# A change to a kernel

A Trainium2 kernel in raw Bass for eight cores. Each change is traced through the code before it is run; then its result is given, and at the end why.

## The reference

~~~python
import jax, jax.numpy as jnp
from jax import lax
import numpy as np
D_MODEL = 1024
BATCH = 8
SEQ = 4096
DEPTH = 2
N_EVEN = (DEPTH + 1) // 2
N_ODD = DEPTH // 2
EPS = 1e-6
A_WIDTH = D_MODEL // 2
CONV_WIDTH = 3
B_WIDTH = D_MODEL // 2
HG_HEADS = 4
HG_DK = B_WIDTH // HG_HEADS
HG_DV = B_WIDTH // HG_HEADS
HG_CHUNK = 64
IN0_SIZES = (A_WIDTH, A_WIDTH, A_WIDTH, B_WIDTH, B_WIDTH, B_WIDTH, B_WIDTH)
IN0_COLS = sum(IN0_SIZES)
IN0_SPLITS = tuple(int(s) for s in np.cumsum(IN0_SIZES)[:-1])
GM_WIDTH = D_MODEL
GM_GROUPS = 4
GM_CHUNK = 128
D_FF = 4 * D_MODEL
kernel_name = "hybrid_conv_hgrn2_gmlp_adaln"
def rmsnorm(x, g):
    xf = x.astype(jnp.float32)
    inv = lax.rsqrt(jnp.mean(xf * xf, axis=-1, keepdims=True) + EPS)
    return (xf * inv).astype(x.dtype) * g
def layernorm(x, g, b):
    xf = x.astype(jnp.float32)
    mu = jnp.mean(xf, axis=-1, keepdims=True)
    xc = xf - mu
    inv = lax.rsqrt(jnp.mean(xc * xc, axis=-1, keepdims=True) + EPS)
    return (xc * inv).astype(x.dtype) * g + b
def ada_modulation(c, w, b):
    m = jnp.einsum('bd,de->be', jax.nn.silu(c), w) + b
    return jnp.split(m[:, None, :], 6, axis=-1)
def short_conv_mixer(gate_b, gate_c, h, w_conv, b_conv):
    z = gate_c * h
    s = z.shape[1]
    zp = jnp.pad(z, ((0, 0), (CONV_WIDTH - 1, 0), (0, 0)))
    conv = b_conv
    for tap in range(CONV_WIDTH):
        conv = conv + zp[:, tap:tap + s, :] * w_conv[tap]
    return gate_b * conv
def hgrn2_mixer(q, f_logit, i, g, lower_bound, gain):
    f32 = jnp.float32
    bsz, s, _ = q.shape
    n_chunks = s // HG_CHUNK
    lb = lower_bound.astype(f32)
    f = lb + (1.0 - lb) * jax.nn.sigmoid(f_logit.astype(f32))
    log_f = jnp.log(f)
    k = 1.0 - f
    def to_chunks(t, d):
        return t.reshape(bsz, n_chunks, HG_CHUNK, HG_HEADS, d).transpose(1, 0, 3, 2, 4)
    qc = to_chunks(q.astype(f32), HG_DK)
    kc = to_chunks(k, HG_DK)
    lfc = to_chunks(log_f, HG_DK)
    vc = to_chunks(i.astype(f32), HG_DV)
    causal = jnp.tril(jnp.ones((HG_CHUNK, HG_CHUNK), dtype=bool))[:, :, None]
    def step(state, inp):
        qb, kb, lfb, vb = inp
        cum = jnp.cumsum(lfb, axis=2)
        o_inter = jnp.einsum('bhck,bhkv->bhcv', qb * jnp.exp(cum), state)
        diff = cum[:, :, :, None, :] - cum[:, :, None, :, :]
        decay = jnp.exp(jnp.where(causal, diff, -jnp.inf))
        scores = jnp.einsum('bhtk,bhtsk,bhsk->bhts', qb, decay, kb)
        o_intra = jnp.einsum('bhts,bhsv->bhtv', scores, vb)
        last = cum[:, :, -1:, :]
        k_dec = kb * jnp.exp(last - cum)
        new_state = (jnp.exp(last[:, :, 0, :])[..., None] * state
                     + jnp.einsum('bhck,bhcv->bhkv', k_dec, vb))
        return new_state, o_inter + o_intra
    s0 = jnp.zeros((bsz, HG_HEADS, HG_DK, HG_DV), f32)
    _, o = lax.scan(step, s0, (qc, kc, lfc, vc))
    o = o.transpose(1, 0, 3, 2, 4).reshape(bsz, s, HG_HEADS, HG_DV)
    o = o * lax.rsqrt(jnp.mean(o * o, axis=-1, keepdims=True) + EPS)
    o = o.reshape(bsz, s, HG_HEADS * HG_DV) * gain.astype(f32) * jax.nn.silu(g.astype(f32))
    return o.astype(q.dtype)
def spatial_gating_mixer(z, ln_g, ln_b, w_s, b_s):
    u, v = jnp.split(z, 2, axis=-1)
    v = layernorm(v, ln_g, ln_b)
    bsz, s, e = v.shape
    vc = v.reshape(bsz, s // GM_CHUNK, GM_CHUNK, GM_GROUPS, e // GM_GROUPS)
    mask = jnp.tril(jnp.ones((GM_CHUNK, GM_CHUNK), dtype=w_s.dtype))
    w = w_s * mask
    mixed = jnp.einsum('gts,bnsgd->bntgd', w, vc) + b_s.T[None, None, :, :, None]
    return u * mixed.reshape(bsz, s, e)
def setup_inputs(seed: int = 0) -> dict:
    key = jax.random.key(seed)
    ks = jax.random.split(key, 24)
    nrm = jax.random.normal
    D = D_MODEL
    inp = {}
    inp["x"] = nrm(ks[0], (BATCH, SEQ, D), jnp.float32)
    inp["c"] = nrm(ks[1], (BATCH, D), jnp.float32)
    inp["ada_w"] = nrm(ks[2], (DEPTH, D, 6 * D), jnp.float32) * D ** -0.5
    inp["ada_b"] = nrm(ks[3], (DEPTH, 6 * D), jnp.float32) * 0.02
    inp["norm_mix_g"] = 1.0 + 0.02 * nrm(ks[4], (DEPTH, D), jnp.float32)
    inp["norm_ffn_g"] = 1.0 + 0.02 * nrm(ks[5], (DEPTH, D), jnp.float32)
    inp["w_in0"] = nrm(ks[6], (N_EVEN, D, IN0_COLS), jnp.float32) * D ** -0.5
    inp["conv_w"] = nrm(ks[7], (N_EVEN, CONV_WIDTH, A_WIDTH), jnp.float32) * CONV_WIDTH ** -0.5
    inp["conv_b"] = 0.02 * nrm(ks[8], (N_EVEN, A_WIDTH), jnp.float32)
    inp["hg_lb"] = 0.5 * nrm(ks[9], (DEPTH + 1, B_WIDTH), jnp.float32)
    inp["hg_gain"] = 1.0 + 0.02 * nrm(ks[10], (N_EVEN, B_WIDTH), jnp.float32)
    inp["w_out0"] = nrm(ks[11], (N_EVEN, A_WIDTH + B_WIDTH, D), jnp.float32) * (A_WIDTH + B_WIDTH) ** -0.5
    inp["w_in1"] = nrm(ks[12], (N_ODD, D, 2 * GM_WIDTH), jnp.float32) * D ** -0.5
    inp["b_in1"] = 0.02 * nrm(ks[13], (N_ODD, 2 * GM_WIDTH), jnp.float32)
    inp["gm_ln_g"] = 1.0 + 0.02 * nrm(ks[14], (N_ODD, GM_WIDTH), jnp.float32)
    inp["gm_ln_b"] = 0.02 * nrm(ks[15], (N_ODD, GM_WIDTH), jnp.float32)
    inp["gm_ws"] = nrm(ks[16], (N_ODD, GM_GROUPS, GM_CHUNK, GM_CHUNK), jnp.float32) * GM_CHUNK ** -0.5
    inp["gm_bs"] = 1.0 + 0.02 * nrm(ks[17], (N_ODD, GM_GROUPS, GM_CHUNK), jnp.float32)
    inp["w_out1"] = nrm(ks[18], (N_ODD, GM_WIDTH, D), jnp.float32) * GM_WIDTH ** -0.5
    inp["w_ff1"] = nrm(ks[19], (DEPTH, D, D_FF), jnp.float32) * D ** -0.5
    inp["w_ff2"] = nrm(ks[20], (DEPTH, D_FF, D), jnp.float32) * D_FF ** -0.5
    inp["final_g"] = 1.0 + 0.02 * nrm(ks[21], (D,), jnp.float32)
    return inp
def reference(x, c, ada_w, ada_b, norm_mix_g, norm_ffn_g, w_in0, conv_w, conv_b,
              hg_lb, hg_gain, w_out0, w_in1, b_in1, gm_ln_g, gm_ln_b, gm_ws, gm_bs,
              w_out1, w_ff1, w_ff2, final_g):
    lower_bounds = jnp.cumsum(jax.nn.softmax(hg_lb.astype(jnp.float32), axis=0), axis=0)
    for layer in range(DEPTH):
        sh1, sc1, g1, sh2, sc2, g2 = ada_modulation(c, ada_w[layer], ada_b[layer])
        h = rmsnorm(x, norm_mix_g[layer]) * (1.0 + sc1) + sh1
        j = layer // 2
        if layer % 2 == 0:
            p = jnp.einsum('bsd,de->bse', h, w_in0[j])
            a_b, a_c, a_h, b_q, b_f, b_i, b_g = jnp.split(p, IN0_SPLITS, axis=-1)
            y_a = short_conv_mixer(a_b, a_c, a_h, conv_w[j], conv_b[j])
            y_b = hgrn2_mixer(b_q, b_f, b_i, b_g, lower_bounds[layer], hg_gain[j])
            y = jnp.einsum('bse,ed->bsd', jnp.concatenate([y_a, y_b], axis=-1), w_out0[j])
        else:
            z = jax.nn.gelu(jnp.einsum('bsd,de->bse', h, w_in1[j]) + b_in1[j])
            y = spatial_gating_mixer(z, gm_ln_g[j], gm_ln_b[j], gm_ws[j], gm_bs[j])
            y = jnp.einsum('bse,ed->bsd', y, w_out1[j])
        x = x + g1 * y
        h = rmsnorm(x, norm_ffn_g[layer]) * (1.0 + sc2) + sh2
        hid = jnp.square(jax.nn.relu(jnp.einsum('bsd,df->bsf', h, w_ff1[layer])))
        x = x + g2 * jnp.einsum('bsf,fd->bsd', hid, w_ff2[layer])
    return rmsnorm(x, final_g)
~~~

## The kernel

This version passes the check below. Parts that the changes do not touch are left out, as marked.

~~~python
import contextlib
import numpy as np
import concourse.bass as bass
import concourse.mybir as mybir
from concourse.bass_utils import run_bass_kernel_spmd
F32 = mybir.dt.float32
BF16 = mybir.dt.bfloat16
AF = mybir.ActivationFunctionType
ALU = mybir.AluOpType
D = 1024
S = 4096
TT = 512
NT = S // TT
# ... lines 14 to 17 left out
V_NMG = 104
V_NFG = 120
V_CONVW = 136
# ... lines 21 to 23 left out
V_BIN1U = 168
V_FING = 176
V_LNG = 184
V_LNB = 192
NVEC = 256
R_BV = 0
R_LNB = 1024
R_BS = 2048
R_FG = 2560
NROW = 3584
C_ID = 0
C_MBD = 128
C_TRIL = 256
# ... lines 37 to 40 left out
T_GELU = "gelu_apprx_tanh_and_others"
# ... lines 42 to 44 left out
    def __init__(self, name, lo=-1, hi=-1):
# ... lines 46 to 48 left out
        self.lo = lo
# ... lines 50 to 57 left out
        self.last = None
class Op:
    __slots__ = ("i", "q", "fn", "cost", "dsem", "table", "nbytes", "preds", "succs", "npred", "key", "end", "tok",
                 "known", "ready")
class Prog:
# ... lines 63 to 69 left out
        self.key_shift = 0
    def dsem(self):
        d = DSem(self.stack.enter_context(self.nc.semaphore("d%d" % len(self.dsems))), len(self.dsems))
        self.dsems.append(d)
        return d
    def buf(self, name, lo, size):
        b = Buf(name, lo, lo + size)
        for o in self.ranged:
            if o.lo < b.hi and b.lo < o.hi:
                b.over.append(o)
                o.over.append(b)
        self.ranged.append(b)
        return b
    def op(self, q, fn, reads=(), writes=(), cost=0.1, dsem=None, table=None, nbytes=0, after=()):
        o = Op()
        o.i = len(self.ops)
# ... lines 86 to 91 stand in the diff
                if x.w is not None:
                    preds.add(x.w)
        for b in writes:
            if b.w is not None:
                preds.add(b.w)
            preds.update(b.r)
            for x in b.over:
                if x.w is not None:
                    preds.add(x.w)
                preds.update(x.r)
        if dsem is not None:
            if dsem.last is not None:
                preds.add(dsem.last)
            dsem.last = o.i
# ... lines 106 to 128 left out
    def schedule(self):
# ... lines 130 to 136 left out
        table = None
# ... lines 138 to 141 left out
        while left:
# ... lines 143 to 173 left out
            if o.dsem is not None:
# ... lines 175 to 198 left out
    def place_waits(self, glob, order):
# ... lines 200 to 204 left out
        for n, o in enumerate(glob):
# ... lines 206 to 208 left out
            for p in sorted(o.preds, key=lambda p: -pos[p]):
                po = ops[p]
                if po.q == "pe" and o.q == "pe" and po.dsem is None:
# ... lines 212 to 222 left out
            if o.dsem is None:
                count[o.q] += 1
                o.tok = (("q", o.q), count[o.q])
            else:
                o.dsem.count += 16
                o.tok = (("d", o.dsem.i), o.dsem.count)
            o.known = dict(k)
        self.q = {}
        for q in ENGINES:
            lst = []
            for kind, x in order[q]:
# ... lines 234 to 241 left out
                if x.dsem is None:
                    lst.append(("o", x.fn, self.sem[q], 1))
                else:
                    lst.append(("o", x.fn, x.dsem.h, 16))
            self.q[q] = lst
        for q in ENGINES:
            if count[q]:
                self.q["sp"].append(("w", self.sem[q], count[q]))
# ... lines 250 to 262 left out
SLOT = 8192
AR = 51680 * 4
KB = 1024
def build_program(ntiles=NT):
    nc = bass.Bass("TRN2", target_bir_lowering=False)
    dt = nc.dram_tensor
    x_d = dt("x", [8, 128, S], F32, kind="ExternalInput").ap()
    vecs_d = dt("vecs", [NVEC, 128], F32, kind="ExternalInput").ap()
    rows_d = dt("rows", [1, NROW], F32, kind="ExternalInput").ap()
# ... lines 272 to 279 left out
    gmws_d = dt("gm_ws", [4, 128, 128], F32, kind="ExternalInput").ap()
    out_d = dt("out", [8, 128, S], F32, kind="ExternalOutput").ap()
    xs_d = dt("xs", [8, 128, S], F32, kind="Internal").ap()
    with contextlib.ExitStack() as stack:
        P = Prog(nc, stack)
        sb = lambda name, shape, dtype: stack.enter_context(nc.sbuf_tensor("sb_" + name, shape, dtype))
# ... lines 286 to 288 left out
        onesD = sb("onesD", [128, 128], BF16)
# ... lines 290 to 297 left out
        ps = stack.enter_context(nc.psum_tensor("ps", [128, 8, 512], F32))
        psT = ps[:, 7, :].bitcast(BF16)
        bank = [Buf("bank%d" % i) for i in range(8)]
        ident = consts[:, C_ID:C_ID + 128]
        maskbd = consts[:, C_MBD:C_MBD + 128]
        tril = consts[:, C_TRIL:C_TRIL + 128]
        cmask = consts[:, C_CMASK:C_CMASK + 512]
        b_consts, b_vcol, b_small, b_sil, b_lb = Buf("consts"), Buf("vcol"), Buf("small"), Buf("sil"), Buf("lb")
        b_mod = [[Buf("mod%d_%d" % (l, g)) for g in range(6)] for l in range(2)]
        b_s1 = [[Buf("s1_%d_%d" % (l, w)) for w in range(2)] for l in range(2)]
        xsb = [[Buf("xs%d_%d" % (t, c)) for c in range(8)] for t in range(NT)]
# ... lines 309 to 323 left out
        class Region:
            def __init__(self, start, end=AR):
                self.o = int(start)
                self.end = int(end)
            def take(self, name, shape, dtype, nbuf=1):
                v, sz = view(self.o, shape, dtype)
                sz = (sz + 31) // 32 * 32
                per = sz // nbuf
                bufs = [P.buf("%s%d" % (name, i), self.o + i * per, per) for i in range(nbuf)]
                self.o += sz
                assert self.o <= self.end, (name, self.o, self.end)
                return v, bufs
        def mm(e, out, lhsT, rhs, start, stop, skip=False):
            return e.matmul(out, lhsT, rhs, start=start, stop=stop, skip_group_check=skip)
        def act(out, in_, func, reads, writes, cost=0.6, table=None, bias=None, scale=1.0):
            if bias is None:
                f = lambda e: e.activation(out=out, in_=in_, func=func, scale=scale)
            else:
                f = lambda e: e.activation(out=out, in_=in_, func=func, bias=bias, scale=scale)
            return P.op("act", f, reads, writes, cost, table=table)
        def tt(out, in0, in1, op, reads, writes, cost=0.68, q="dve"):
            return P.op(q, lambda e: e.tensor_tensor(out=out, in0=in0, in1=in1, op=op), reads, writes, cost)
        def stt(out, in0, scalar, in1, op0, op1, reads, writes, cost=0.75):
            return P.op("dve", lambda e: e.scalar_tensor_tensor(out=out, in0=in0, scalar=scalar, in1=in1, op0=op0,
                                                                op1=op1), reads, writes, cost)
        def ts(out, in0, s1, s2, op0, op1, reads, writes, cost=0.44):
            if s2 is None:
                f = lambda e: e.tensor_scalar(out=out, in0=in0, scalar1=s1, scalar2=None, op0=op0)
            else:
                f = lambda e: e.tensor_scalar(out=out, in0=in0, scalar1=s1, scalar2=s2, op0=op0, op1=op1)
            return P.op("dve", f, reads, writes, cost)
        def dma(q, out, in_, reads, writes, ds, nbytes, after=()):
            return P.op(q, lambda e: e.dma_start(out=out, in_=in_), reads, writes, 0.4, dsem=ds, nbytes=nbytes,
                        after=after)
        def memset(ap, val, writes, q="dve"):
            return P.op(q, lambda e: e.memset(ap, val), (), writes, 0.1)
        nmain = [0]
        mains = [[0, 1, 2]]
# ... lines 362 to 368 stand in the diff
                for k, (a, b) in enumerate(pairs):
                    ins = mm(e, ps[:, bk, :], a, b, start and k == 0, stop and k == n - 1)
                return ins
            return P.op("pe", f, reads, [bank[bk]], cost)
        def mod(l, grp, c):
            return modc[:, l * 48 + grp * 8 + c:l * 48 + grp * 8 + c + 1]
        def scol(l, which, c):
            o = l * 16 + which * 8 + c
            return s1c[:, o:o + 1]
        def vc(base, i):
            return vcol[:, base + i:base + i + 1]
        wslot = [P.buf("wslot%d" % k, k * SLOT, SLOT) for k in range(16)]
        wds = [P.dsem() for _ in range(16)]
# ... lines 382 to 386 left out
        def slot_view(k, kind):
            v, _ = view(k * SLOT, [128, SLOT // 2], BF16)
            return v.rearrange("p (a b) -> p a b", b=(512 if kind == "k" else D))
        def load_w(k, kind, src):
            pool_dma(slot_view(k, kind), src, [], [wslot[k]], wds[k], 2 << 20)
        w0v = win0_d.rearrange("(kc p) e -> p kc e", p=128)
        wo0v = wout0_d.rearrange("(kc p) e -> p kc e", p=128)
        w1v = win1_d.rearrange("(kc p) e -> p kc e", p=128)
        wo1v = wout1_d.rearrange("(kc p) e -> p kc e", p=128)
        d_c, d_v = P.dsem(), P.dsem()
# ... lines 397 to 421 left out
        def ada_piece(l, pc, ap, b, ds):
# ... lines 423 to 425 left out
            def f(e):
                ins = None
                for es in range(2):
                    for kc in range(8):
                        ins = mm(e, ps[:, bk, es:es + 1], ap[:, kc, es * 128:(es + 1) * 128], siluc[:, kc:kc + 1],
                                 kc == 0, kc == 7)
                return ins
# ... lines 433 to 437 left out
            if pc % 4 == 3 and grp in (1, 4):
                w = 0 if grp == 1 else 1
                base = (V_NMG if w == 0 else V_NFG) + l * 8
                o = l * 16 + w * 8
                stt(s1c[:, o:o + 8], modc[:, l * 48 + grp * 8:l * 48 + grp * 8 + 8], 1.0, vcol[:, base:base + 8],
                    ALU.add, ALU.mult, [b_mod[l][grp], b_vcol], [b_s1[l][w]], 0.15)
        RM = Region(72 * KB, 144 * KB)
        hT1, hTb1 = RM.take("hT1", [128, 8, TT], BF16, 8)
        vt1, vtb1 = RM.take("vt1", [128, 4, 512], BF16, 4)
        ycA1, ycAb1 = RM.take("ycA1", [128, 4, TT], BF16, 4)
        Sr, Srb = RM.take("Sr", [128, 14, 128], F32, 14)
# ... lines 449 to 454 stand in the diff
        Kb = [P.buf("K%d" % i, k0 + i * 3136, 3136) for i in range(2)]
        RM.o += 6336
        Q, Qb = RM.take("Q", [128, 4, TT], BF16, 4)
        scT, scTb = RM.take("scT", [128, 2, 512], BF16, 2)
        kdT, kdTb = RM.take("kdT", [128, 2, 512], BF16, 2)
        invo, (invob,) = RM.take("invo", [128, TT], F32)
        t1, (t1b,) = RM.take("t1", [128, TT], F32)
        RM = Region(144 * KB, 160 * KB)
        hT0, hTb0 = RM.take("hT0", [128, 8, TT], BF16, 8)
        vt0, vtb0 = RM.take("vt0", [128, 4, 512], BF16, 4)
        ycA0, ycAb0 = RM.take("ycA0", [128, 4, TT], BF16, 4)
        RM = Region(160 * KB, 176 * KB)
        xr, xrb = RM.take("xr", [128, 8, TT], F32, 8)
        RM = Region(176 * KB)
# ... lines 469 to 471 left out
        RM = Region(186.25 * KB)
        invB, (b_inv,) = RM.take("invB", [128, TT], F32)
        tmp, tmpb = RM.take("tmp", [128, 2, TT], F32, 2)
        ad1, (ad1b,) = RM.take("ad1", [128, 8, 256], BF16)
        ycB, ycBb = RM.take("ycB", [128, 4, TT], BF16, 4)
        osq, (osqb,) = RM.take("osq", [128, TT], BF16)
        hal, halb = RM.take("hal", [128, 4, 8], F32, 4)
        el, elb = RM.take("el", [128, 2, 8], F32, 2)
        hTs, hTbs = [hT0, hT1], [hTb0, hTb1]
        vts, vtbs = [vt0, vt1], [vtb0, vtb1]
        ycAs, ycAbs = [ycA0, ycA1], [ycAb0, ycAb1]
# ... lines 483 to 509 stand in the diff
                 invB, b_inv, tmp, tmpb)
        WV, WF, WQ, WG, WC, WH, WB, WO0, WO1 = range(9)
        win = {k: slot_view(k, "k") for k in range(9)}
        def m0_proj(t, slot, j):
            p = t % 2
            bk = next_main()
            w = win[slot]
            group8(bk, lambda k: w[:, k, j * 128:(j + 1) * 128], lambda k: hTs[p][:, k, :],
                   [wslot[slot]] + hTbs[p])
            return bk
        def m0_v(t, g):
            p = t % 2
            bk = next_main()
            w = win[WV]
            group8(bk, lambda k: hTs[p][:, k, g * 128:(g + 1) * 128], lambda k: w[:, k, :],
                   [wslot[WV]] + hTbs[p])
            act(vts[p][:, g, :], ps[:, bk, :], AF.Copy, [bank[bk]], [vtbs[p][g]])
        def m0_f(t, j):
            s = (j % 2) * 5
            bk = m0_proj(t, WF, j)
            act(G[:, s, :], ps[:, bk, :], AF.Tanh, [bank[bk]], [Gb[s]], table=T_SILU, scale=0.5)
        def m0_g(t, j):
            bk = m0_proj(t, WG, j)
            act(sg[:, j, :], ps[:, bk, :], AF.Silu, [bank[bk]], [sgb[j]], table=T_SILU)
        def c8(ap, t=64):
            return ap.rearrange("p (c t) -> p c t", t=t)
        def m0_gates(t, j):
# ... lines 537 to 565 left out
        def m0_unit(t, j):
# ... lines 567 to 619 left out
            for part in range(2):
                def fX(e, part=part):
                    ins = None
                    for c in range(part * 4, part * 4 + 4):
                        ins = mm(e, ps[:, BO, c * 64:(c + 1) * 64].rearrange("p (a t) -> p a t", t=32),
# ... lines 625 to 633 left out
        def m0_conv(t, j):
# ... lines 635 to 641 left out
            act(acc[:, r, :], zz[:, r, 2:TT + 2], AF.Identity, [zzb[r], b_vcol], [accb[r]], 0.75, bias=vc(V_CONVB, j),
                scale=vc(V_CONVW, 8 + j))
            act(hal[:, j, 0:2], zz[:, r, TT:TT + 2], AF.Copy, [zzb[r]], [halb[j]], 0.22)
            for tap in (1, 0):
                stt(acc[:, r, :], zz[:, r, tap:tap + TT], vc(V_CONVW, tap * 4 + j), acc[:, r, :], ALU.mult, ALU.add,
                    [zzb[r], accb[r], b_vcol], [accb[r]])
            bk = m0_proj(t, WB, j)
            tt(ycAs[p][:, j, :], ps[:, bk, :], acc[:, r, :], ALU.mult, [bank[bk], accb[r]], [ycAbs[p][j]])
# ... lines 650 to 656 stand in the diff
                       lambda k: ycAs[p][:, k, :] if k < 4 else ycB[:, k - 4, :],
                       [wslot[WO0 + c // 4]] + ycAbs[p] + ycBb)
                stt(xr[:, s, :], ps[:, bk, :], mod(0, 2, c), xr[:, s, :], ALU.mult, ALU.add,
# ... lines 660 to 711 stand in the diff
            R = Region(160 * KB)
            xa1, xab1 = R.take("fx1%d" % l, [128, 8, TT], F32, 8)
            xas, xabs = [xa0, xa1], [xab0, xab1]
            h, hb = R.take("fh%d" % l, [128, 8, TT], BF16, 8)
            rt, rtb = R.take("frt%d" % l, [128, 2, TT], BF16, 2)
            R = Region(186.25 * KB)
            inv, (invb_,) = R.take("finv%d" % l, [128, TT], F32)
            if final:
                tm, tmb = R.take("ftm%d" % l, [128, 1, TT], F32, 1)
                fiv, (fivb,) = R.take("ffiv%d" % l, [128, TT], F32)
                fsq, fsqb = R.take("fsq%d" % l, [128, 8, TT], BF16, 8)
            else:
# ... lines 724 to 730 stand in the diff
                xa, xab = xas[t % 2], xabs[t % 2]
                for q in range(4):
                    dma("sp", xa[:, 2 * q:2 * q + 2, :],
                        xs_d[2 * q:2 * q + 2, :, t * TT:(t + 1) * TT].rearrange("c p t -> p c t"),
                        xsb[t][2 * q:2 * q + 2], xab[2 * q:2 * q + 2], lsem[t % 2][q], 1 << 19)
            def norm_f(t):
                xa, xab = xas[t % 2], xabs[t % 2]
                for c in range(8):
# ... lines 739 to 743 left out
                for c in range(8):
                    tb = c % len(tmb)
                    tt(tm[:, tb, :], xa[:, c, :], inv, ALU.mult, [xab[c], invb_], [tmb[tb]])
                    act(h[:, c, :], tm[:, tb, :], AF.Identity, [tmb[tb], b_mod[l][3], b_s1[l][1]], [hb[c]], 0.75,
                        bias=mod(l, 3, c), scale=scol(l, 1, c))
            def ff1(t, half):
                for fl in range(16):
                    fc = half * 16 + fl
                    bk = next_main()
                    w = w1[fc // 4]
                    group8(bk, lambda k: w[:, k, (fc % 4) * 128:(fc % 4) * 128 + 128], lambda k: h[:, k, :],
                           [wslot[m1s[fc // 4]]] + hb)
                    r = fl % 2
                    act(rt[:, r, :], ps[:, bk, :], AF.Relu, [bank[bk]], [rtb[r]])
                    tt(hid[:, fl, :], rt[:, r, :], rt[:, r, :], ALU.mult, [rtb[r]], [hidb[fl]], 0.43)
            def ff2(t, half):
                xa, xab = xas[t % 2], xabs[t % 2]
                for c in range(8):
                    bk = next_main()
                    for part in range(2):
                        def lhs(k, part=part):
# ... lines 765 to 773 left out
            def store(t, dst, bufs):
                xa, xab = xas[t % 2], xabs[t % 2]
                for q in range(4):
                    dma("sp", dst[2 * q:2 * q + 2, :, t * TT:(t + 1) * TT].rearrange("c p t -> p c t"),
                        xa[:, 2 * q:2 * q + 2, :], xab[2 * q:2 * q + 2], bufs[2 * q:2 * q + 2],
                        ssem[t % 2][q], 1 << 19)
            def final_norm(t):
                xa, xab = xas[t % 2], xabs[t % 2]
                bk = next_main()
                group8(bk, lambda k: onesD[:], lambda k: fsq[:, k, :], [b_small] + fsqb)
                act(fiv, ps[:, bk, :], AF.Ln, [bank[bk], b_small], [fivb], 0.7, T_EXP, epsc[:, 0:1])
                act(fiv, fiv, AF.Exp, [fivb], [fivb], 0.6, T_EXP, scale=-0.5)
                for c in range(8):
# ... lines 787 to 832 stand in the diff
            onb, (onbb,) = R.take("onb", [128, 128], BF16)
            st6, st6b = R.take("st6", [128, 4, 16], F32, 4)
            mv, (mvb,) = R.take("mv", [128, 4, 2], F32)
            rs, (rsb,) = R.take("rs", [128, 4], F32)
            nb, (nbb,) = R.take("nb", [128, 4], F32)
            R = Region(186.25 * KB)
            invB, (b_inv,) = R.take("m1inv", [128, TT], F32)
# ... lines 840 to 923 stand in the diff
                           [wslot[4 + c // 4]] + ymb)
# ... lines 925 to 942 stand in the diff
            def _(e):
                P.emit("pe", e)
            @block.scalar
            def _(e):
                P.emit("act", e)
            @block.vector
            def _(e):
                P.emit("dve", e)
            @block.gpsimd
            def _(e):
                P.emit("pool", e)
            @block.sync
            def _(e):
# ... lines 956 to 1011 left out
~~~

## The check

Each version is built for the chip and then run in the instruction-level simulator with its race detector on. The run must end, and the outputs must be finite and agree with the reference within bounds. A version can fail by a data race, a semaphore race, a deadlock, NaN or inf, wrong values, a read of memory that it has not written, or a refusal by the build. The simulator fills memory that was never written with NaN and refuses most reads of bytes that still belong to an earlier tile. The race detector takes semaphore waits and drains, with what follows from them, as order. Queue order serves between TensorE's matmuls and transposes, except in the row-tile case below; on another engine it does not order a compute instruction's write after an earlier compute instruction's read, whatever the distance. It also counts as data races, when nothing orders them, two engines on one PSUM bank and 32-partition quadrant, reads included; two matmuls from different row tiles of one tiling mode into one bank and quadrant; and two Pool instructions in which different Q7 cores both read or both write the same 16 partitions, the cores being counted from each operand's start partition. A wait on an engine's compute instruction covers its earlier compute instructions. Most reads of SBUF or PSUM bytes last written under another tensor's name are refused, padding included.

## Change 1, to the kernel above

~~~diff
--- before.py
+++ after.py
@@ -86,6 +86,7 @@
         o.q, o.fn, o.cost, o.dsem, o.table, o.nbytes = q, fn, cost, dsem, table, nbytes
         preds = set(a.i for a in after if a is not None)
         for b in reads:
+            assert b.w is not None or b.lo < 0, b.name
             if b.w is not None:
                 preds.add(b.w)
             for x in b.over:
@@ -362,7 +363,7 @@
         def next_main():
             nmain[0] += 1
             return mains[0][nmain[0] % len(mains[0])]
-        def group8(bk, lhs, rhs, reads, n=8, start=True, stop=True, cost=1.8):
+        def group8(bk, lhs, rhs, reads, n=8, start=True, stop=True, cost=1.73):
             pairs = [(lhs(k), rhs(k)) for k in range(n)]
             def f(e):
                 ins = None
@@ -449,6 +450,7 @@
         Sc, Scb = RM.take("Sc", [128, 4, 128], F32, 4)
         Sb, Sbb = RM.take("Sb", [128, 16, 128], BF16, 16)
         sg, sgb = RM.take("sg", [128, 4, TT], BF16, 4)
+        G0 = RM.o
         G, Gb = RM.take("G", [128, 10, TT], F32, 10)
         k0 = RM.o
         Kf, _ = view(k0, [128, 3168], BF16)
@@ -483,27 +485,35 @@
         ad1s = P.dsem()
         xls = [P.dsem() for _ in range(8)]
         xss = [P.dsem() for _ in range(8)]
-        nx = [0]
-        def x_load(xr, xrb, src, sbufs, c, t):
-            s = nx[0] % len(xrb)
-            nx[0] += 1
+        nx = {}
+        def x_load(ring, src, sbufs, c, t):
+            xr, xrb, base = ring
+            n = nx.get(base, 0)
+            nx[base] = n + 1
+            s = base + n % 4
             dma("sp", xr[:, s, :], src[c, :, t * TT:(t + 1) * TT], sbufs, [xrb[s]], xls[s], 1 << 18)
             return s
-        def norm(l, which, t, src, sb_of, xr, xrb, h, hb, invB, b_inv, tmp, tmpb):
+        def norm_a(t, src, sb_of, xr, xrb, sq, sqb):
             for c in range(8):
-                s = x_load(xr, xrb, src, sb_of(t, c), c, t)
-                act(h[:, c, :], xr[:, s, :], AF.Square, [xrb[s]], [hb[c]])
+                s = x_load((xr, xrb, 0), src, sb_of(t, c), c, t)
+                act(sq[:, c, :], xr[:, s, :], AF.Square, [xrb[s]], [sqb[c]])
             bk = next_main()
-            group8(bk, lambda k: onesD[:], lambda k: h[:, k, :], [b_small] + hb)
+            group8(bk, lambda k: onesD[:], lambda k: sq[:, k, :], [b_small] + sqb)
+            return bk
+        def norm_inv(bk, invB, b_inv):
             act(invB, ps[:, bk, :], AF.Ln, [bank[bk], b_small], [b_inv], 0.7, T_EXP, epsc[:, 0:1])
             act(invB, invB, AF.Exp, [b_inv], [b_inv], 0.6, T_EXP, scale=-0.5)
+        def norm_b(l, which, t, src, sb_of, xr, xrb, h, hb, invB, b_inv, tmp, tmpb):
             sh = 0 if which == 0 else 3
             for c in range(8):
-                s = x_load(xr, xrb, src, sb_of(t, c), c, t)
+                s = x_load((xr, xrb, 0), src, sb_of(t, c), c, t)
                 tb = c % 2
                 tt(tmp[:, tb, :], xr[:, s, :], invB, ALU.mult, [xrb[s], b_inv], [tmpb[tb]])
                 act(h[:, c, :], tmp[:, tb, :], AF.Identity, [tmpb[tb], b_mod[l][sh], b_s1[l][which]], [hb[c]], 0.75,
                     bias=mod(l, sh, c), scale=scol(l, which, c))
+        def norm(l, which, t, src, sb_of, xr, xrb, h, hb, invB, b_inv, tmp, tmpb):
+            norm_inv(norm_a(t, src, sb_of, xr, xrb, h, hb), invB, b_inv)
+            norm_b(l, which, t, src, sb_of, xr, xrb, h, hb, invB, b_inv, tmp, tmpb)
         def m0_norm(t):
             p = t % 2
             norm(0, 0, t, x_d, lambda t, c: [], xr, xrb, hTs[p], hTbs[p],
@@ -650,7 +660,7 @@
         def m0_out(t):
             p = t % 2
             for c in range(8):
-                s = x_load(xr, xrb, x_d, [], c, t)
+                s = x_load((xr, xrb, 4), x_d, [], c, t)
                 bk = next_main()
                 w = win[WO0 + c // 4]
                 group8(bk, lambda k: w[:, k, (c % 4) * 128:(c % 4) * 128 + 128],
@@ -660,52 +670,58 @@
                     [bank[bk], xrb[s], b_mod[0][2]], [xrb[s]])
                 dma("sp", xs_d[c, :, t * TT:(t + 1) * TT], xr[:, s, :], [xrb[s]], [xsb[t][c]], xss[s], 1 << 18)
         for n in range(8):
-            v, _ = view(5 * SLOT + n * 4096, [128, 8, 256], BF16)
-            b = P.buf("ada0_%d" % n, 5 * SLOT + n * 4096, 4096)
+            v, _ = view(n * 4096, [128, 8, 256], BF16)
+            b = P.buf("ada0_%d" % n, n * 4096, 4096)
             ada_piece(0, n, v, b, P.dsem())
-        for k, ch in ((WF, 4), (WG, 6), (WV, 5), (WQ, 3), (WC, 1), (WH, 2), (WB, 0)):
+        xst = []
+        for t in range(2):
+            xv, xvb = Region(G0 if t == 0 else 7 * SLOT).take("x0_%d" % t, [128, 8, TT], F32, 8)
+            xst.append((xv, xvb))
+            for q in range(4):
+                dma("sp", xv[:, 2 * q:2 * q + 2, :], x_d[2 * q:2 * q + 2, :, t * TT:(t + 1) * TT].rearrange("c p t -> p c t"),
+                    [], xvb[2 * q:2 * q + 2], xls[t * 4 + q], 1 << 19)
+        for k, ch in ((WV, 5), (WC, 1), (WH, 2), (WB, 0), (WF, 4), (WG, 6), (WQ, 3)):
             load_w(k, "k", w0v[:, :, ch * 512:(ch + 1) * 512])
         memset(hal[:], 0.0, halb)
         memset(Sc[:], 0.0, Scb)
         memset(Kf, 0.0, Kb)
-        m0_norm(0)
+        for t in range(2):
+            xv, xvb = xst[t]
+            h, hb = hTs[t], hTbs[t]
+            for c in range(8):
+                act(h[:, c, :], xv[:, c, :], AF.Square, [xvb[c]], [hb[c]])
+            bk = next_main()
+            group8(bk, lambda k: onesD[:], lambda k: h[:, k, :], [b_small] + hb)
+            norm_inv(bk, invB, b_inv)
+            for c in range(8):
+                tt(xv[:, c, :], xv[:, c, :], invB, ALU.mult, [xvb[c], b_inv], [xvb[c]])
+                act(h[:, c, :], xv[:, c, :], AF.Identity, [xvb[c], b_mod[0][0], b_s1[0][0]], [hb[c]], 0.75,
+                    bias=mod(0, 0, c), scale=scol(0, 0, c))
         m0_ada = [8, 9, 10, 11] + list(range(12, 24))
+        for t in range(2):
+            for g in range(4):
+                m0_v(t, g)
+        for t in range(2):
+            for j in range(4):
+                m0_conv(t, j)
+        for n in m0_ada[:4]:
+            ada_piece(0, n, ad1, ad1b, ad1s)
         for k in range(2):
             load_w(WO0 + k, "k", wo0v[:, :, k * 512:(k + 1) * 512])
-        for n in m0_ada[:4]:
-            ada_piece(0, n, ad1, ad1b, ad1s)
-        for t in range(NT):
-            for pr in range(2):
-                j0, j1 = 2 * pr, 2 * pr + 1
-                m0_f(t, j0)
-                m0_f(t, j1)
-                m0_g(t, j0)
-                m0_g(t, j1)
-                m0_gates(t, j0)
-                m0_gates(t, j1)
-                if pr == 0:
-                    for g in range(4):
-                        m0_v(t, g)
-                m0_unit(t, j0)
-                m0_conv(t, j0)
-                if pr == 0 and t + 1 < NT:
-                    m0_norm(t + 1)
-                m0_unit(t, j1)
-                m0_conv(t, j1)
-                if t < 6:
-                    for n in m0_ada[4 + 2 * t + pr:5 + 2 * t + pr]:
-                        ada_piece(0, n, ad1, ad1b, ad1s)
-            m0_out(t)
+        def m0_pair(t, j):
+            for i in (j, j + 1):
+                m0_f(t, i)
+            for i in (j, j + 1):
+                m0_g(t, i)
+        def m0_step_ada(t, k):
+            if t < 6:
+                for n in m0_ada[4 + 2 * t + k:5 + 2 * t + k]:
+                    ada_piece(0, n, ad1, ad1b, ad1s)
         def ffn(l, final, m1s, m2s):
             w1 = [slot_view(k, "k") for k in m1s]
             w2 = [slot_view(k, "w") for k in m2s]
             v1 = wff1_d[l].rearrange("(kc p) e -> p kc e", p=128)
             v2 = wff2_d[l].rearrange("(fc p) d -> p fc d", p=128)
-            for half in range(2):
-                for i in range(half * 4, half * 4 + 4):
-                    load_w(m1s[i], "k", v1[:, :, i * 512:(i + 1) * 512])
-                for i in range(half * 4, half * 4 + 4):
-                    load_w(m2s[i], "w", v2[:, i * 4:(i + 1) * 4, :])
             ho, xo = (144, 128) if final else (128, 144)
             hid, hidb = Region(ho * KB).take("hid%d" % l, [128, 16, TT], BF16, 16)
             xa0, xab0 = Region(xo * KB).take("fx0%d" % l, [128, 8, TT], F32, 8)
@@ -724,7 +740,6 @@
                 tm, tmb = R.take("ftm%d" % l, [128, 2, TT], F32, 2)
                 adr = [R.take("fad%d_%d" % (l, i), [128, 8, 256], BF16) for i in range(2)]
                 ads = [P.dsem(), P.dsem()]
-            mains[0] = [0, 1, 2, 3, 4, 5, 6, 7]
             lsem = [[P.dsem() for _ in range(4)] for _ in range(2)]
             ssem = [[P.dsem() for _ in range(4)] for _ in range(2)]
             def load(t):
@@ -787,46 +802,56 @@
                     stt(xa[:, c, :], xa[:, c, :], vc(V_FING, c), fiv, ALU.mult, ALU.mult,
                         [xab[c], fivb, b_vcol], [xab[c]])
                 store(t, out_d, [Buf("o") for _ in range(8)])
-            load(0)
-            norm_f(0)
-            for t in range(NT):
-                if not final and 1 <= t <= 6:
-                    for n in range(4 * (t - 1), 4 * t):
-                        ada_piece(1, n, adr[n % 2][0], adr[n % 2][1][0], ads[n % 2])
-                if t + 1 < NT:
-                    load(t + 1)
-                ff1(t, 0)
-                ff2(t, 0)
-                ff1(t, 1)
-                if t + 1 < NT:
-                    norm_f(t + 1)
-                ff2(t, 1)
-                if final:
-                    final_norm(t)
-                else:
-                    store(t, xs_d, xsb[t])
-        ffn(0, False, [WV, WF, WG, WQ, WO0, WO1, 10, 11], [WC, WH, WB, 9, 12, 13, 14, 15])
+            def pre():
+                P.key_shift = -300
+                load(0)
+                norm_f(0)
+                P.key_shift = 0
+            def run(hook):
+                for half in range(2):
+                    for i in range(half * 4, half * 4 + 4):
+                        load_w(m1s[i], "k", v1[:, :, i * 512:(i + 1) * 512])
+                    for i in range(half * 4, half * 4 + 4):
+                        load_w(m2s[i], "w", v2[:, i * 4:(i + 1) * 4, :])
+                mains[0] = [0, 1, 2, 3, 4, 5, 6, 7]
+                for t in range(NT):
+                    if not final and 1 <= t <= 6:
+                        for n in range(4 * (t - 1), 4 * t):
+                            ada_piece(1, n, adr[n % 2][0], adr[n % 2][1][0], ads[n % 2])
+                    if t + 1 < NT:
+                        load(t + 1)
+                    ff1(t, 0)
+                    ff2(t, 0)
+                    ff1(t, 1)
+                    if t + 1 < NT:
+                        norm_f(t + 1)
+                    if t == NT - 1 and hook is not None:
+                        hook()
+                    ff2(t, 1)
+                    if final:
+                        final_norm(t)
+                    else:
+                        store(t, xs_d, xsb[t])
+            return pre, run
         def m1():
             l = 1
-            for i in (2, 3, 0, 1):
-                load_w((i + 2) % 4, "k", w1v[:, :, i * 512:(i + 1) * 512])
-            for i in range(2):
-                load_w(4 + i, "k", wo1v[:, :, i * 512:(i + 1) * 512])
             wi = [slot_view((k + 2) % 4, "k") for k in range(4)]
             wo = [slot_view(4 + k, "k") for k in range(2)]
-            mains[0] = [0, 1, 2, 3, 4, 5]
-            R = Region(96 * KB, 128 * KB)
+            R = Region(80 * KB, 88 * KB)
+            RB, RBb = R.take("RB", [128, 8, 128], F32, 8)
+            bsB, (bsb,) = R.take("bsB", [128, 512], F32)
+            ws, (wsb,) = R.take("ws", [128, 4, 128], F32)
+            R = Region(88 * KB, 128 * KB)
+            sq, sqb = R.take("m1sq", [128, 8, TT], BF16, 8)
             vn, vnb = R.take("vn", [128, 4, D], BF16, 4)
             uT, ub = R.take("u", [128, 8, TT], BF16, 8)
             ym, ymb = R.take("ym", [128, 8, TT], BF16, 8)
-            RB, RBb = R.take("RB", [128, 8, 128], F32, 8)
             R = Region(128 * KB)
             gv, gvb = R.take("gv", [128, 8, 512], F32, 8)
             xr, xrb = R.take("m1x", [128, 8, TT], F32, 8)
             h1, hb1 = R.take("m1h1", [128, 8, TT], BF16, 8)
             t1, t1b = R.take("m1t", [128, 2, TT], F32, 2)
-            bsB, (bsb,) = R.take("bsB", [128, 512], F32)
-            ws, (wsb,) = R.take("ws", [128, 4, 128], F32)
+            R = Region(176 * KB)
             h0, hb0 = R.take("m1h0", [128, 8, TT], BF16, 8)
             hs, hbs = [h0, h1], [hb0, hb1]
             wmT, (wmb,) = R.take("wmT", [128, 4, 128], BF16)
@@ -840,84 +865,64 @@
             tmp, tmpb = R.take("m1tmp", [128, 2, TT], F32, 2)
             bvB, (bvb,) = R.take("bvB", [128, D], F32)
             gp, gpb = R.take("gp", [128, 2, 512], F32, 2)
-            d1, d2, d3 = P.dsem(), P.dsem(), P.dsem()
-            dma("sp", bvB, rows_d[0:1, R_BV:R_BV + D].partition_broadcast(128), [], [bvb], d1, 1 << 19)
-            dma("sp", bsB, rows_d[0:1, R_BS:R_BS + 512].partition_broadcast(128), [], [bsb], d2, 1 << 18)
-            dma("sp", ws, gmws_d.rearrange("g t s -> t g s"), [], [wsb], d3, 1 << 18)
-            tt(ws, ws, tril.unsqueeze(1).to_broadcast([128, 4, 128]), ALU.mult, [wsb, b_consts], [wsb])
-            memset(onb, 1.0, [onbb])
-            bk0 = next_main()
-            def f(e):
-                ins = None
-                for g in range(4):
-                    ins = e.transpose(out=ps[:, bk0, g * 128:(g + 1) * 128], in_=ws[:, g, :], identity=ident)
-                return ins
-            P.op("pe", f, [wsb, b_consts], [bank[bk0]], 0.8)
-            act(wmT, ps[:, bk0, :].rearrange("p (g t) -> p g t", t=128), AF.Copy, [bank[bk0]], [wmb])
-            bk1 = next_main()
-            P.op("pe", lambda e: mm(e, ps[:, bk1, :], onb, wmT.rearrange("p g t -> p (g t)"), True, True),
-                 [onbb, wmb], [bank[bk1]], 0.25)
-            for ec in range(8):
-                g = ec // 2
-                stt(RB[:, ec, :], ps[:, bk1, g * 128:(g + 1) * 128], vc(V_LNB, ec), bsB[:, g * 128:(g + 1) * 128],
-                    ALU.mult, ALU.add, [bank[bk1], b_vcol, bsb], [RBb[ec]], 0.35)
-            def n1(t):
+            xb = lambda t, c: [xsb[t][c]]
+            nbk = {}
+            def n1a(t):
+                nbk[t] = norm_a(t, xs_d, xb, xr, xrb, sq, sqb)
+            def n1i(t):
+                norm_inv(nbk[t], invB, b_inv)
+            def n1b(t):
+                norm_b(1, 0, t, xs_d, xb, xr, xrb, hs[t % 2], hbs[t % 2], invB, b_inv, tmp, tmpb)
+            def v_mm(t, k):
                 h, hb = hs[t % 2], hbs[t % 2]
-                norm(1, 0, t, xs_d, lambda t, c: [xsb[t][c]], xr, xrb, h, hb, invB, b_inv,
-                     tmp, tmpb)
-            def v_part(t):
-                h, hb = hs[t % 2], hbs[t % 2]
-                for g in range(4):
-                    for hh in range(2):
-                        bk = next_main()
-                        w = wi[2 + hh]
-                        group8(bk, lambda k: h[:, k, g * 128:(g + 1) * 128], lambda k: w[:, k, :],
-                               [wslot[hh]] + hb)
-                        tt(gp[:, hh, :], ps[:, bk, :], bvB[:, hh * 512:(hh + 1) * 512], ALU.add, [bank[bk], bvb], [gpb[hh]])
-                        i = g * 2 + hh
-                        act(gv[:, i, :], gp[:, hh, :], AF.Gelu_apprx_tanh, [gpb[hh]], [gvb[i]], table=T_GELU)
-                        P.op("dve", lambda e, g=g, hh=hh, i=i: e.bn_stats(out=st6[:, g, hh * 6:hh * 6 + 6], in_=gv[:, i, :]),
-                             [gvb[i]], [st6b[g]], 0.69)
-                    P.op("dve", lambda e, g=g: e.bn_aggr(out=mv[:, g, :], in_=st6[:, g, 0:12]), [st6b[g]], [mvb], 0.21)
+                g, hh = k // 2, k % 2
+                bk = next_main()
+                w = wi[2 + hh]
+                group8(bk, lambda k: h[:, k, g * 128:(g + 1) * 128], lambda k: w[:, k, :], [wslot[hh]] + hb)
+                tt(gp[:, hh, :], ps[:, bk, :], bvB[:, hh * 512:(hh + 1) * 512], ALU.add, [bank[bk], bvb], [gpb[hh]])
+                act(gv[:, k, :], gp[:, hh, :], AF.Gelu_apprx_tanh, [gpb[hh]], [gvb[k]], table=T_GELU)
+                P.op("dve", lambda e: e.bn_stats(out=st6[:, g, hh * 6:hh * 6 + 6], in_=gv[:, k, :]),
+                     [gvb[k]], [st6b[g]], 0.69)
+                if hh:
+                    P.op("dve", lambda e: e.bn_aggr(out=mv[:, g, :], in_=st6[:, g, 0:12]), [st6b[g]], [mvb], 0.21)
+            def v_rs():
                 act(rs, mv[:, :, 1], AF.Ln, [mvb, b_small], [rsb], 0.25, T_EXP, epsc[:, 0:1])
                 act(rs, rs, AF.Exp, [rsb], [rsb], 0.25, T_EXP, scale=-0.5)
                 stt(nb, mv[:, :, 0], -1.0, rs, ALU.mult, ALU.mult, [mvb, rsb], [nbb], 0.1)
+            def v_ln():
                 for g in range(4):
+                    gg = gv[:, 2 * g:2 * g + 2, :].rearrange("p a b -> p (a b)")
+                    rd = [gvb[2 * g], gvb[2 * g + 1], rsb, nbb]
                     if g % 2 == 0:
-                        act(vn[:, g, :], gv[:, 2 * g:2 * g + 2, :].rearrange("p a b -> p (a b)"), AF.Identity,
-                            [gvb[2 * g], gvb[2 * g + 1], rsb, nbb], [vnb[g]], 1.3, bias=nb[:, g:g + 1],
-                            scale=rs[:, g:g + 1])
+                        act(vn[:, g, :], gg, AF.Identity, rd, [vnb[g]], 1.3, bias=nb[:, g:g + 1], scale=rs[:, g:g + 1])
                     else:
-                        ts(vn[:, g, :], gv[:, 2 * g:2 * g + 2, :].rearrange("p a b -> p (a b)"), rs[:, g:g + 1],
-                           nb[:, g:g + 1], ALU.mult, ALU.add, [gvb[2 * g], gvb[2 * g + 1], rsb, nbb], [vnb[g]], 0.8)
-            def u_part(t):
+                        ts(vn[:, g, :], gg, rs[:, g:g + 1], nb[:, g:g + 1], ALU.mult, ALU.add, rd, [vnb[g]], 0.8)
+            def u_mm(t, ec):
                 h, hb = hs[t % 2], hbs[t % 2]
-                for ec in range(8):
-                    bk = next_main()
-                    w = wi[ec // 4]
-                    group8(bk, lambda k: w[:, k, (ec % 4) * 128:(ec % 4) * 128 + 128], lambda k: h[:, k, :],
-                           [wslot[2 + ec // 4]] + hb)
-                    act(uT[:, ec, :], ps[:, bk, :], AF.Gelu_apprx_tanh, [bank[bk], b_vcol], [ub[ec]], 0.65, T_GELU,
-                        vc(V_BIN1U, ec))
-            def c_part(t):
-                for ec in range(8):
-                    bk = 6 + ec % 2
-                    def f(e, ec=ec, bk=bk):
-                        ins = None
-                        for g in range(4):
-                            ins = mm(e, ps[:, bk, g * 128:(g + 1) * 128], vn[:, g, ec * 128:(ec + 1) * 128],
-                                     wmT[:, ec // 2, :], True, True)
-                        return ins
-                    P.op("pe", f, vnb + [wmb], [bank[bk]], 0.4)
-                    r = ec % 2
-                    stt(t1[:, r, :].rearrange("p (g t) -> p g t", t=128),
-                        ps[:, bk, :].rearrange("p (g t) -> p g t", t=128), vc(V_LNG, ec),
-                        RB[:, ec, :].unsqueeze(1).to_broadcast([128, 4, 128]), ALU.mult, ALU.add,
-                        [bank[bk], b_vcol, RBb[ec]], [t1b[r]])
-                    tt(ym[:, ec, :], t1[:, r, :], uT[:, ec, :], ALU.mult, [t1b[r], ub[ec]], [ymb[ec]])
+                bk = next_main()
+                w = wi[ec // 4]
+                group8(bk, lambda k: w[:, k, (ec % 4) * 128:(ec % 4) * 128 + 128], lambda k: h[:, k, :],
+                       [wslot[2 + ec // 4]] + hb)
+                act(uT[:, ec, :], ps[:, bk, :], AF.Gelu_apprx_tanh, [bank[bk], b_vcol], [ub[ec]], 0.69, T_GELU,
+                    vc(V_BIN1U, ec))
+            def c_mm(ec):
+                bk = 6 + ec % 2
+                def f(e):
+                    ins = None
+                    for g in range(4):
+                        ins = mm(e, ps[:, bk, g * 128:(g + 1) * 128], vn[:, g, ec * 128:(ec + 1) * 128],
+                                 wmT[:, ec // 2, :], True, True)
+                    return ins
+                P.op("pe", f, vnb + [wmb], [bank[bk]], 0.4)
+                r = ec % 2
+                stt(t1[:, r, :].rearrange("p (g t) -> p g t", t=128),
+                    ps[:, bk, :].rearrange("p (g t) -> p g t", t=128), vc(V_LNG, ec),
+                    RB[:, ec, :].unsqueeze(1).to_broadcast([128, 4, 128]), ALU.mult, ALU.add,
+                    [bank[bk], b_vcol, RBb[ec]], [t1b[r]])
+                tt(ym[:, ec, :], t1[:, r, :], uT[:, ec, :], ALU.mult, [t1b[r], ub[ec]], [ymb[ec]])
             def o_part(t):
                 for c in range(8):
-                    s = x_load(xr, xrb, xs_d, [xsb[t][c]], c, t)
+                    s = x_load((xr, xrb, 4), xs_d, [xsb[t][c]], c, t)
                     bk = next_main()
                     w = wo[c // 4]
                     group8(bk, lambda k: w[:, k, (c % 4) * 128:(c % 4) * 128 + 128], lambda k: ym[:, k, :],
@@ -925,18 +930,110 @@
                     stt(xr[:, s, :], ps[:, bk, :], mod(l, 2, c), xr[:, s, :], ALU.mult, ALU.add,
                         [bank[bk], xrb[s], b_mod[l][2]], [xrb[s]])
                     dma("sp", xs_d[c, :, t * TT:(t + 1) * TT], xr[:, s, :], [xrb[s]], [xsb[t][c]], xss[s], 1 << 18)
-            n1(0)
-            v_part(0)
-            for t in range(NT):
-                u_part(t)
-                if t + 1 < NT:
-                    n1(t + 1)
-                c_part(t)
-                if t + 1 < NT:
-                    v_part(t + 1)
-                o_part(t)
-        m1()
-        ffn(1, True, [6, 7, 8, 9, 2, 3, 12, 13], [10, 11, 0, 1, 4, 5, 14, 15])
+            def pre():
+                P.key_shift = -300
+                d1, d2, d3 = P.dsem(), P.dsem(), P.dsem()
+                dma("sp", bvB, rows_d[0:1, R_BV:R_BV + D].partition_broadcast(128), [], [bvb], d1, 1 << 19)
+                dma("sp", bsB, rows_d[0:1, R_BS:R_BS + 512].partition_broadcast(128), [], [bsb], d2, 1 << 18)
+                dma("sp", ws, gmws_d.rearrange("g t s -> t g s"), [], [wsb], d3, 1 << 18)
+                tt(ws, ws, tril.unsqueeze(1).to_broadcast([128, 4, 128]), ALU.mult, [wsb, b_consts], [wsb])
+                memset(onb, 1.0, [onbb])
+                bk0 = next_main()
+                def f(e):
+                    ins = None
+                    for g in range(4):
+                        ins = e.transpose(out=ps[:, bk0, g * 128:(g + 1) * 128], in_=ws[:, g, :], identity=ident)
+                    return ins
+                P.op("pe", f, [wsb, b_consts], [bank[bk0]], 0.8)
+                act(wmT, ps[:, bk0, :].rearrange("p (g t) -> p g t", t=128), AF.Copy, [bank[bk0]], [wmb])
+                bk1 = next_main()
+                P.op("pe", lambda e: mm(e, ps[:, bk1, :], onb, wmT.rearrange("p g t -> p (g t)"), True, True),
+                     [onbb, wmb], [bank[bk1]], 0.25)
+                for ec in range(8):
+                    g = ec // 2
+                    stt(RB[:, ec, :], ps[:, bk1, g * 128:(g + 1) * 128], vc(V_LNB, ec), bsB[:, g * 128:(g + 1) * 128],
+                        ALU.mult, ALU.add, [bank[bk1], b_vcol, bsb], [RBb[ec]], 0.35)
+                n1a(0)
+                n1i(0)
+                n1b(0)
+                P.key_shift = 0
+            def run():
+                for i in (2, 3, 0, 1):
+                    load_w((i + 2) % 4, "k", w1v[:, :, i * 512:(i + 1) * 512])
+                for i in range(2):
+                    load_w(4 + i, "k", wo1v[:, :, i * 512:(i + 1) * 512])
+                mains[0] = [0, 1, 2, 3, 4, 5]
+                for k in range(8):
+                    v_mm(0, k)
+                n1a(1)
+                v_rs()
+                n1i(1)
+                v_ln()
+                n1b(1)
+                for t in range(NT):
+                    for k in range(8):
+                        u_mm(t, k)
+                        c_mm(k)
+                        if t + 1 < NT:
+                            v_mm(t + 1, k)
+                        if k == 2 and t + 2 < NT:
+                            n1a(t + 2)
+                    if t + 1 < NT:
+                        v_rs()
+                        if t + 2 < NT:
+                            n1i(t + 2)
+                        v_ln()
+                    if t + 2 < NT:
+                        n1b(t + 2)
+                    if t == NT - 1:
+                        f1[0]()
+                    o_part(t)
+            return pre, run
+        f1 = ffn(1, True, [6, 7, 8, 9, 2, 3, 11, 12], [0, 1, 10, 13, 4, 5, 14, 15])
+        m0_pair(0, 0)
+        m0_gates(0, 0)
+        for t in range(NT):
+            last = t == NT - 1
+            m0_gates(t, 1)
+            m0_unit(t, 0)
+            if t >= 2:
+                m0_conv(t, 0)
+            if 2 <= t + 1 < NT:
+                m0_norm(t + 1)
+            m0_pair(t, 2)
+            m0_gates(t, 2)
+            if last:
+                m0_conv(t, 1)
+            m0_unit(t, 1)
+            if last:
+                m0_conv(t, 2)
+            elif t >= 2:
+                m0_conv(t, 1)
+            m0_step_ada(t, 0)
+            m0_gates(t, 3)
+            if last:
+                m0_conv(t, 3)
+            m0_unit(t, 2)
+            if t >= 2 and not last:
+                m0_conv(t, 2)
+            if t + 1 < NT:
+                m0_pair(t + 1, 0)
+                m0_gates(t + 1, 0)
+            m0_unit(t, 3)
+            if t >= 2 and not last:
+                m0_conv(t, 3)
+            m0_step_ada(t, 1)
+            if 2 <= t + 1 < NT:
+                for g in range(4):
+                    m0_v(t + 1, g)
+            if last:
+                f0_pre, f0_run = ffn(0, False, [WV, WF, WG, WQ, WO0, WO1, 10, 11], [WC, WH, WB, 9, 12, 13, 14, 15])
+                f0_pre()
+            m0_out(t)
+        m1_pre, m1_run = m1()
+        f0_run(m1_pre)
+        m1_run()
+        f1[1](None)
         P.schedule()
         with nc.Block() as block:
             @block.tensor
~~~

### Trace

1. Hunks in order.
 - `op` gains `assert b.w is not None or b.lo < 0` on reads.
 - `group8` has a new default cost, which only steers the scheduler.
 - `G0` records the offset of `G`.
 - `x_load` takes a ring `(xr, xrb, base)` of four slots. `norm` is split into `norm_a`, `norm_inv` and `norm_b`, and `norm_a` returns its PSUM bank.
 - `m0_out` uses ring base 4.
 - The ada0 pieces move to bytes 0 to 32 KiB, and tiles 0 and 1 of x are staged at `G0` and at `7 * SLOT`.
 - Both tiles' norm, `m0_v` and `m0_conv` are hoisted.
 - `ffn` returns `pre` and `run`, and `load_w` moves into `run`.
 - `m1` gets new regions (80-88 KiB, 88-128, 128 up, 176 up), a separate `sq`, and per-k functions with `n1a`, `n1i` and `n1b`.
 - A new main order interleaves pairs, gates, units and the `pre` hooks.

2. Space in m1. RB is 8*128*4 = 4096, bsB 2048 and ws 4*128*4 = 2048. The sum is 8192, exactly `Region(80 * KB, 88 * KB)`. Next, sq, vn, uT and ym are 8192 each, 32768 of 40960. From 176 KiB = 180224: h0 ends at 188416, wmT at 189440, onb at 189696, st6 at 189952, mv at 189984, rs at 190016 and nb at 190048. The next region starts at 190720. These all fit.

3. Can the staged x be overwritten before its reads? `G0` = 72+8+4+4+7+2+4+4 = 105 KiB, so tile 0 fills 105-121 KiB, inside G (105-125). Tile 1 fills 56-72 KiB, slots 7 and 8. `load_w(WO0 + k, ...)` is recorded after the tile 1 norm, and `m0_f` writes G later still. `P.buf` links overlapping ranges and `preds.update(x.r)` orders the writes. The ada0 pieces overlap slots 0-3, whose loads are also recorded later. The staged `tt` and `act` name `xvb[c]`, so both true dependences are held.

4. Rings. `s = base + n % 4`: norm loads cycle through slots 0..3 and output loads through 4..7. A load names `xrb[s]` as written and the last use names it as read, so reuse waits. Each `xls[s]` also chains through `dsem.last`. No semaphore is shared without order.

5. Hoisted m0 work. `m0_conv` runs (0,0..3), (1,0..3), then t = 2..7 in the loop, so each `hal[:, j]` carries t in order. ycA0 is rewritten by tile 2 only after `m0_out(0)`. `m0_v(t + 1)` follows `m0_unit(t, 3)` and writes the buffer of t-1. `m0_norm(2)` in trip 1 writes hT0 after tile 0's uses.

6. `m0_pair(t, 2)` writes G slots 0 and 5 before `m0_unit(t, 1)`. Does that unit still read slot 5? The unit's and gates' bodies are left out, so this cannot be settled from the printed lines.

7. `f0_pre` at t = 7 loads xa0 at 144-160 KiB, over hT0, vt0 and ycA0, while tile 7 uses the p = 1 set. Its h is at 176 KiB and its inv and tm lie over invB and tmp, while ycB, which `m0_out(7)` reads, starts at 196.25 KiB. It is untouched. ada pieces 12..23 are done by t = 5, before `mod(0, 3, c)` is read.

8. `m1_pre` is hooked after `ff1(7, 1)`. RB lies over slot 10 and sq over slot 11, both ff1 weights whose last reads are recorded. xr 144-160 lies over xa0 (tile 6), while tile 7 is in xa1 and hid is 128-144. xs of tile 0 is ordered by `xsb[0]`. Within `pre`, `n1a(0)` is followed at once by `n1i(0)`, so that bank is intact.

9. `f1[0]()` at the last m1 tile writes xa0 (128-144, old gv) and h (176-184, old h0). Tile 7 used h1 and `o_part` uses xr slots 4-7 with ym. The overlaps are ordered.

10. The split norm now keeps a PSUM bank live between two calls: `nbk[t] = norm_a(...)`, then `norm_inv(nbk[t], invB, b_inv)`. Is another group placed in that bank in between? In the run, `mains[0] = [0, 1, 2, 3, 4, 5]` and `next_main` gives `mains[0][nmain[0] % 6]`. It reserves nothing. First case: `n1a(1)`, `v_rs()`, `n1i(1)`. `v_rs` allocates no bank, so tile 1 is correct.

11. Trip t = 0 at k = 2: `u_mm(0,2)`, `c_mm(2)`, `v_mm(1,2)`, then `n1a(2)` at count N, bank N % 6. Then k = 3: u takes N+1 and v N+2. k = 4: N+3 and N+4. k = 5: N+5 and N+6. `c_mm` uses only banks 6 and 7. N+6 modulo 6 is N's bank, so `v_mm(1, 5)` writes `ps[:, bk, :]` over the mean square. k = 6 and 7 take N+7 to N+10, none of them that bank again. `n1i(2)` comes after the loop over k.

12. Could the dependency tracker save it? It follows recorded order: `P.op("pe", f, reads, [bank[bk]], cost)` for `v_mm(1, 5)` replaces the writer of `bank[bk]`, and the later Ln reads `[bank[bk], b_small]`. Its predecessor is therefore the v matmul. `key_shift` is 0 here, and no priority moves the Ln ahead of its recorded writer. The accesses are ordered, so no race arises; the data is simply another product.

13. What that product holds: columns of `h @ w_in1` for v before bias, 128 tokens by 512 features, of both signs. The eight matmuls replace rather than add, because `start and k == 0` opens the group; the Trainium skill's PSUM page states that such a first matmul overwrites. `act(invB, ps[:, bk, :], AF.Ln, ...)` with bias eps = 1e-6 takes Ln of about as many negative as positive values. The logarithm of a negative number is NaN, Exp keeps it, and `tt(tmp..., invB, ALU.mult)` carries it into h of tile 2 and on through every v and u matmul.

14. Middle trip t = 3 repeats this for tile 5, and t = 5 is the last, for tile 7. Tiles 2 to 7 are all hit. In trip 6, `t + 2 < NT` is false.

15. Weighing: the overwritten bank is certain on every schedule and is properly synchronised, so neither race nor deadlock precedes it from this cause. The build finds no space fault in the printed sums. The hidden unit code in step 6 is only a possible second fault. The forecast is NaN arising at the Ln of tile 2 in m1; finite wrong values are the lesser alternative, should Ln be modelled differently on negative input.

Verdict before the run: it produces NaN or inf (chance of passing: 4 in 100).

### Result

The version produced NaN or inf.

~~~text
NonfiniteError: dt.float32@ps_set+2560:[[4096, 128], [1, 512]]_acted has 32041 nan elements, 48.89068603515625%
~~~

## Trying a fix

Steps 10 to 13 found this fault. In `ps`, rows of 4096 and offset 2560 = 5*512 name bank 5; 32041 NaN of 65536 fit Ln over a signed product. The mean square needs a bank outside `next_main`'s rotation until `n1i`, keeping the early `n1a`.

~~~diff
--- before.py
+++ after.py
@@ -494,9 +494,10 @@
             dma("sp", xr[:, s, :], src[c, :, t * TT:(t + 1) * TT], sbufs, [xrb[s]], xls[s], 1 << 18)
             return s
-        def norm_a(t, src, sb_of, xr, xrb, sq, sqb):
+        def norm_a(t, src, sb_of, xr, xrb, sq, sqb, bk=None):
             for c in range(8):
                 s = x_load((xr, xrb, 0), src, sb_of(t, c), c, t)
                 act(sq[:, c, :], xr[:, s, :], AF.Square, [xrb[s]], [sqb[c]])
-            bk = next_main()
+            if bk is None:
+                bk = next_main()
             group8(bk, lambda k: onesD[:], lambda k: sq[:, k, :], [b_small] + sqb)
             return bk
@@ -869,5 +870,5 @@
             nbk = {}
             def n1a(t):
-                nbk[t] = norm_a(t, xs_d, xb, xr, xrb, sq, sqb)
+                nbk[t] = norm_a(t, xs_d, xb, xr, xrb, sq, sqb, 5)
             def n1i(t):
                 norm_inv(nbk[t], invB, b_inv)
@@ -963,5 +964,5 @@
                 for i in range(2):
                     load_w(4 + i, "k", wo1v[:, :, i * 512:(i + 1) * 512])
-                mains[0] = [0, 1, 2, 3, 4, 5]
+                mains[0] = [0, 1, 2, 3, 4]
                 for k in range(8):
                     v_mm(0, k)
~~~

In m1's run, u, v and output groups rotate over banks 0 to 4, `c_mm` keeps 6 and 7, and bank 5 holds only the mean square from `n1a` to `n1i`. The call in `pre` is followed at once by its Ln, so the eight-bank rotation there cannot intervene. Dependences still follow recorded order, and no space is added. The remaining risk is a hidden wrong value, chiefly G's slots in step 6. Chance of passing: 85 in 100.

The patched version passed the check.

The pass confirms that keeping bank 5 out of the run's rotation removes the NaN, and the check found no second fault behind it; the patched version was not run on a chip. It is a cure: the early `n1a` and late `n1i` stay. It gives up the sixth bank for u, v and output groups. Recording `n1i` directly after `n1a` would also leave no bank claim between them, at the cost of the split; it was not run. No hunk was tested alone.

## Why change 1 failed

The deciding rule comes from the code: `P.op` orders accesses as recorded and keeps no value alive, and `next_main` reserves nothing. The Trainium skill's PSUM page adds that a first matmul overwrites. In the kernel before the change, `norm` recorded the Ln right after its group, with no bank claim between them. A chip would overwrite the same bank and be harmed (not run).

The trace in hindsight. The forecast before the first run was right, and steps 10 to 13 decided it. The recount agrees: six claims over k = 3, 4 and 5, then N+7 to N+10. Step 14's range, tiles 2 to 7, also holds, since `t + 2 < NT` ends at t = 5. Step 15's NaN is confirmed; the message names no tile, so tile 2 as the first one hit rests on the recorded order.

Step 6 rested on left-out unit and gates bodies. The patched version keeps those same calls in that order and passed the check, so the doubt did not become a failure there.

To carry over. When a change splits a helper so that a PSUM result is read some calls after its group, count the round-robin bank claims between the write and the read. A tracker that orders accesses in recorded order lets a later group overwrite the result without any race.
